# A change to a kernel

A Trainium2 kernel in raw Bass. Each change is traced through the code before it is run; then its result is given, and at the end why.

## The inputs

From the reference program:

~~~python
D_MODEL = 1024
BATCH = 1
SEQ = 256
DEPTH = 1
CHUNK = 64
N_MEM = 256
SB_HEADS = 8
SB_HEAD_DIM = 64
SB_WIDTH = SB_HEADS * SB_HEAD_DIM
SB_BLOCK = 128
CONV_CH = 256
CONV_WIDTH = 31
SSM_CH = 256
SSM_GROUP = 16
SSM_GROUPS = SSM_CH // SSM_GROUP
SSM_STATE = 64
MIX_WIDTH = SB_WIDTH + CONV_CH + SSM_CH
IN_PROJ = 3 * SB_WIDTH + 2 * CONV_CH + SSM_CH
XA_HEADS = 4
XA_HEAD_DIM = D_MODEL // XA_HEADS
XA_WIDTH = XA_HEADS * XA_HEAD_DIM
FFN_HIDDEN = ((int(math.ceil(8 * D_MODEL / 3)) + 255) // 256) * 256
EPS = 1e-6
DEPTH_2 = 2
GRID_W = 64
QBLOCK = 128
NORM_EPS = 1e-6
ROPE_THETA = 10000.0
NEG_INF = -1e30
MLA_HEADS = 8
MLA_Q_RANK = 384
MLA_KV_RANK = 256
MLA_NOPE = 64
MLA_ROPE = 32
MLA_V = 64
DIL_PAIRS = ((128, 1), (512, 4), (2048, 16))
DIL_HALF = 64
DIL_SLOTS = 4
DIL_GROUPS = len(DIL_PAIRS)
DIL_HEADS = DIL_SLOTS * DIL_GROUPS
DIL_HEAD_DIM = 64
GQA_HEADS = 16
GQA_KV_HEADS = 4
GQA_HEAD_DIM = 64
FFN_HIDDEN_2 = -(-8 * D_MODEL // (3 * 256)) * 256
def setup_inputs(seed=0):
    out = dict(first_inputs(seed))
    for name, value in second_inputs(seed + 1).items():
        if name != "x":
            out[name + "_2"] = value
    return out
def setup_inputs(seed=0):
    import zlib
    import numpy as np
    out = dict(_drawn_inputs(seed))
    spreads = {}
    factors = {'norm_mix_g': 2.799,
     'sb_q_norm_g': 8.0,
     'sb_k_norm_g': 8.0,
     'conv_ln_g': 5.487,
     'conv_ln_b': 5.408,
     'ssm_lam_re': 8.0,
     'branch_norm_g': 3.388,
     'norm_xa_g': 8.0,
     'norm_mem_g': 8.0,
     'xa_q_norm_g': 8.0,
     'xa_k_norm_g': 8.0,
     'norm_ffn_g': 4.391,
     'mix_norm_ab_2': 8.0,
     'mla_q_norm_2': 8.0,
     'mla_kv_norm_2': 8.0,
     'mix_norm_c_2': 8.0,
     'gqa_q_norm_2': 8.0,
     'gqa_k_norm_2': 8.0,
     'ffn_norm_2': 3.854,
     'final_norm_2': 2.837}
    for name, (base, spread) in spreads.items():
        noise = np.random.default_rng([zlib.crc32(name.encode()), seed]).standard_normal(out[name].shape)
        drawn = base * np.exp(spread * noise) if base else spread * noise
        out[name] = __import__('jax').numpy.asarray(drawn.astype(out[name].dtype))
    for name, factor in factors.items():
        out[name] = (out[name] * factor).astype(out[name].dtype)
    return out
~~~

## The kernel

This version passes the check below. Parts that the changes do not touch are left out, as marked.

~~~python
import math
from contextlib import ExitStack
import concourse.bass as bass
from concourse import mybir
F32 = mybir.dt.float32
F32R = mybir.dt.float32r
ALU = mybir.AluOpType
ACT = mybir.ActivationFunctionType
AX = mybir.AxisListType
P = 128
T = 256
TT = T // P
# ... lines 13 to 45 left out
        self.bank = {}
# ... lines 47 to 56 left out
    def tile(self, name, idx, engine, ends=None, bank=None):
        self.tile_no[name, idx] = self.tiles
        self.bank_no[name, idx] = len(self.ring)
        self.bank[name, idx] = len(self.ring) % 4 if bank is None else bank
# ... lines 61 to 95 left out
def make_plan():
# ... lines 97 to 151 left out
    p.piece(("gkv", 0))
    p.tile("gk", 0, "dve", None, 0)
    p.tile("gk", 1, "dve", ("gkv", 0), 1)
    for j, (b0, b1) in enumerate(((2, 3), (5, 6), (0, 1), (2, 3))):
        p.piece(("gq", j))
        p.tile("gq", 2 * j, "dve", None, b0)
        p.tile("gq", 2 * j + 1, "dve", ("gq", j), b1)
    p.piece(("gkv", 1))
    p.tile("gv", 0, "act", None, 5)
    p.tile("gv", 1, "act", ("gkv", 1), 6)
# ... lines 162 to 167 left out
def make_stats():
# ... lines 169 to 171 left out
    names += [("norm", 2, 0)]
    names += [("xq", h, 1) for h in range(4)]
    names += [("norm", 3, 0), ("norm", 4, 0), ("lat", 0, 2), ("lat", 1, 1), ("norm", 5, 0), ("norm", 6, 0)]
    names += [("g", j, 1) for j in G_ORDER]
    names += [("norm", 7, 0)]
# ... lines 177 to 229 left out
def build(nc, ins, out, consts, const_at, early_consts):
    plan = make_plan()
    stat_no, group_no = make_stats()
    pieces = plan.pieces
    ctx = ExitStack()
    with ctx:
# ... lines 236 to 239 left out
        bank = [ctx.enter_context(nc.psum_tensor(f"bank{i}", [P, 512], F32)) for i in range(8)]
# ... lines 241 to 249 left out
        ones = sb("ones", [P, P])
# ... lines 251 to 361 left out
        x_sum = sb("x_sum", [P, 512])
# ... lines 363 to 381 left out
        s_hf = sem("normed_ready"); s_hhi = sem("act_hi_ready"); s_h = sem("act_ready")
        s_res = sem("residual_ready")
        s_xsq = sem("x_squares_ready"); s_acc = sem("x_squares_added"); s_xss = sem("x_squares_summed")
        s_xhi = sem("x_hi_ready"); s_xlo = sem("x_lo_ready")
        s_colx = sem("x_rms_columns_out"); s_col = sem("x_rms_columns"); s_den = sem("mean_square_ready")
# ... lines 387 to 420 left out
        LOADS = {"gq": 4, "gqa_wo": 4}
# ... lines 422 to 476 left out
        def stat_release(n):
            name, idx = next(k for k, v in stat_no.items() if v == n)
            if name == "norm":
# ... lines 480 to 484 left out
            if name == "g":
                return ev["dve"], (plan.evac["gq", 2 * idx + 1] if idx < 4 else plan.evac["gk", 1])[1]
# ... lines 487 to 493 left out
        def _(sp):
# ... lines 495 to 503 left out
            PLAIN = {"wk": "xa_wk", "wv": "xa_wv", "w_out": "w_out", "wq": "xa_wq", "xa_wo": "xa_wo",
                     "gkv": "gqa_w_kv_2", "w_out_ab": "w_out_ab_2"}
            def load(name):
# ... lines 507 to 519 left out
                elif kind == "gq":
# ... lines 521 to 595 left out
                at_ = slice(512 * half, 512 * half + 512)
                sp.dma_start(by_token[:, 1, at_], y_tok[:, 1, at_]).then_inc(s_store, 16)
            sp.wait_ge(s_store, 48)
        @block.gpsimd
        def _(pool):
            pool.memset(ones[:], 1.0).then_inc(pool_step, 1)
            pool.memset(negones[:], -1.0).then_inc(pool_step, 1)
            pool.memset(eps[:], EPS).then_inc(pool_step, 1)
            pool.memset(conv_in, 0.0).then_inc(pool_step, 1)
            pool.wait_ge(s_landed[0], 16)
            pool.dma_start(m_tok, ins["mem"][0].rearrange("(t p) d -> p t d", p=P)).then_inc(s_mem, 16)
            for k, n in enumerate(("ssm_b_re", "ssm_b_im")):
                pool.dma_start(b_raw[:, k, :, :], ins[n][0].rearrange("(s g) q h -> (g q) s h", g=2)).then_inc(s_bc, 16)
            for k, n in enumerate(("ssm_c_re", "ssm_c_im")):
                pool.dma_start(c_raw[:, k, :, :], ins[n][0].rearrange("(a g) h q -> (g h) a q", a=2)).then_inc(s_bc, 16)
            pool.dma_start(pw2, ins["conv_pw2_w"][0].rearrange("(c p) n -> p c n", p=P)).then_inc(s_wsmall, 16)
            pool.dma_start(glu, ins["ssm_glu_w"][0].rearrange("(c p) n -> p c n", p=P)).then_inc(s_wsmall, 16)
            pool.wait_ge(s_toksq, 1)
            pool.wait_ge(s_tok[0], 1)
            pool.wait_ge(s_tr, TR_RAW + 4)
            pool.memset(b_nat, 0.0).then_inc(pool_step, 1)
            def add_squares(n):
                at_ = 4 * (n - 2)
                half = (x_sum[:, 0:T], x_sum[:, T:2 * T])
                pool.wait_ge(s_xsq, at_ + 2)
                if n > 2:
                    pool.wait_ge(s_xss, n - 2)
                pool.tensor_tensor(x_sum[:], hf[:, 0, :], hf[:, 1, :], ALU.add).then_inc(s_acc, 1)
                for j in range(2):
                    pool.wait_ge(s_xsq, at_ + 3 + j)
                    pool.wait_ge(s_acc, at_ + 1 + j)
                    pool.tensor_tensor(x_sum[:], x_sum[:], hf[:, j, :], ALU.add).then_inc(s_acc, 1)
                pool.wait_ge(s_acc, at_ + 3)
                pool.tensor_tensor(half[0], half[0], half[1], ALU.add).then_inc(s_acc, 1)
            add_squares(2)
            add_squares(3)
            pool.dma_start(late, consts[:, early_consts:]).then_inc(s_late, 16)
            for n in range(4, 8):
                add_squares(n)
            pool.dma_start(final_gain, ins["final_norm_2"].rearrange("(a n) -> a n", a=1).to_broadcast([P, D])).then_inc(s_gain, 16)
        @block.scalar
        def _(act):
            steps = [0]
            def step(instruction):
                steps[0] += 1
                instruction.then_inc(act_step, 1)
                act.wait_ge(act_step, steps[0])
            def split(g, h):
                landed, free = split_waits(g, h)
                if free is not None:
                    act.wait_ge(tile_done, free)
                act.wait_ge(s_landed[g % SLOTS], landed)
                n = half_words(g)
                act.activation(whi[g % SLOTS][:, h * n:h * n + n], raw[g % SLOTS][:, h * n:h * n + n], ACT.Copy)\
                   .then_inc(s_split_hi, 1)
            def after(name, idx):
                for g, h in plan.ends[name, idx]:
                    if g < len(pieces):
                        split(g, h)
            def tile_in(name, idx):
                act.wait_ge(tile_done, tile_value(name, idx))
                return ring_bank(name, idx)
            def evacuate(name, idx, dst, scale=1.0, rows=P, cols=T, first=0, follow=True):
                b = tile_in(name, idx)
                act.activation(dst, b[first:rows, 0:cols], ACT.Copy, scale=scale).then_inc(ev["act"], 1)
                if follow:
                    after(name, idx)
            def squares(stat, number, src, width):
                n = SQ[stat] + number
                if n >= 2:
                    act.wait_ge(s_ss, n - 1)
                act.activation(sq[:, n % 2, 0:width], src, ACT.Square).then_inc(s_sq, 1)
            def x_high(n, m):
                g_ = NORM_GAIN[n] + m
# ... lines 670 to 676 stand in the diff
                if n in (2, 4, 6):
                    act.activation(x_eps[:], ss, ACT.Copy, scale=EPS / D, bias=EPS * EPS)
                act.activation(r, ss, ACT.Ln, scale=1.0 / D, bias=eps[:, 0:1]).then_inc(s_rms, 1)
                act.wait_ge(s_rms, 2 * k + 1)
                act.activation(x_rms[:], r, ACT.Exp, scale=-0.5).then_inc(s_rms, 1)
            def x_rms_columns(n):
                k = 1 if n == 4 else 2
                act.wait_ge(s_col, k)
                act.activation(x_rms_col[:], bank[3 + 2 * k][:, 0:4].rearrange("p (t k) -> p t k", t=2), ACT.Copy).then_inc(s_colx, 1)
                act.wait_ge(s_colx, k)
            def rms_from(stat, width=T):
                n = stat_no[stat]
                act.wait_ge(s_den, DEN[stat] + 1)
                r = rms[:, n % 2, 0:width]
                act.activation(r, r, ACT.Ln).then_inc(s_rms, 1)
                act.wait_ge(s_rms, 2 * n + 1)
                act.activation(r, r, ACT.Exp, scale=-0.5).then_inc(s_rms, 1)
            def rms_of(stat, src, count, width=T):
                n = stat_no[stat]
                groups = {"branch": 3 if stat[1] == 0 else 1, "lat": 2 if stat[1] == 0 else 1}.get(stat[0], 1)
                act.wait_ge(s_ss, SQ[stat] + groups)
                if n >= 2:
                    release = stat_release(n - 2)
                    act.wait_ge(*release)
                r = rms[:, n % 2, 0:width]
                act.activation(r, src, ACT.Ln, scale=1.0 / count, bias=eps[:, 0:1]).then_inc(s_rms, 1)
                act.wait_ge(s_rms, 2 * n + 1)
                act.activation(r, r, ACT.Exp, scale=-0.5).then_inc(s_rms, 1)
            def token_scale(which, tok, landed):
                for t in range(TT):
                    act.wait_ge(*landed[t])
                    act.activation((rms, v_sb)[t].rearrange("p a n -> p (a n)"), tok[:, t, :], ACT.Square,
                                   accum_out=tok_sums[:, which, t:t + 1]).then_inc(s_toksq, 1)
                act.wait_ge(s_toksq, 2 * which + 2)
                act.activation(tok_scale[:, which, :], tok_sums[:, which, :], ACT.Ln, scale=1.0 / D, bias=eps[:, 0:1])\
                   .then_inc(s_tokln, 1)
                act.wait_ge(s_tokln, which + 1)
                act.activation(tok_scale[:, which, :], tok_scale[:, which, :], ACT.Exp, scale=-0.5).then_inc(s_tokr, 1)
                act.wait_ge(s_tokr, which + 1)
            def normed_high(which, c):
                hi, gain = (act_hi, mem_hi)[which], (mix_gain, col[:, ROW["norm_mem_g"]:ROW["norm_mem_g"] + KC])[which]
                act.wait_ge(s_tr, (TR_X, TR_MEM)[which] + c + 1)
                act.activation(hi[:, c, :], bank[4 + c % 4][:, (c // 4) * T:(c // 4) * T + T], ACT.Copy,
                               scale=gain[:, c:c + 1]).then_inc(s_nhi, 1)
            act.dma_start(rows[0:KC, :], ins["norm_mix_g"].rearrange("a n -> (a n)").rearrange("(r p) -> r p", p=P)).then_inc(s_mix, 16)
            act.dma_start(cst[:, 0:P], consts[:, 0:P]).then_inc(s_ident, 16)
            act.dma_start(cst[:, P:], consts[:, P:early_consts]).then_inc(s_cst, 16)
            act.dma_start(tap_rows[0:62, :], ins["conv_dw_w"][0].rearrange("j (c p) -> (j c) p", p=P)).then_inc(s_rows, 16)
            act.dma_start(log_dt[:], ins["ssm_log_dt"][0:1, :].to_broadcast([P, 16])).then_inc(s_rows, 16)
            act.preload_act_table_set(LN_EXP_TABLES)
            act.wait_ge(pool_step, 4)
            act.wait_ge(s_tr, 1)
            act.activation(mix_gain[:], bank[4][:, 0:KC], ACT.Copy).then_inc(s_trev, 1)
            token_scale(0, x_tok, [(s_x[t], 16) for t in range(TT)])
            act.activation(sq.rearrange("p a n -> p (a n)"), x_tok[:, 1, :], ACT.Copy, scale=tok_scale[:, 0, 1:2])\
               .then_inc(s_tok[1], 1)
            act.wait_ge(s_trev, 1)
            for h in range(2):
                split(0, h)
                for c in range(4 * h, 4 * h + 4):
                    normed_high(0, c)
            for g in range(1, SLOTS):
                split(g, 0)
                split(g, 1)
            def sigmoid(x, dst):
                step(act.activation(dst, x, ACT.Exp, scale=-1.0))
                step(act.activation(dst, dst, ACT.Ln, bias=1.0))
                return act.activation(dst, dst, ACT.Exp, scale=-1.0)
            def coef(k):
                return ssm_col[:, k, :]
            dt_, lrdt, angle, mag, sin_, half_sin = (coef(k) for k in range(6))
            token_scale(1, m_tok, [(s_mem, 16)] * TT)
            act.activation(m_tok[:, 1, :], m_tok[:, 1, :], ACT.Copy, scale=tok_scale[:, 1, 1:2]).then_inc(s_tok[1], 1)
            for i in range(2):
                evacuate("u", i, u[:, i, :])
# ... lines 752 to 1075 left out
            x_rms_columns(4)
# ... lines 1077 to 1115 left out
            ffn_tail(1, 6, lambda: pair_squares("gk", "g", 0, 4, split_last=False))
            x_rms_of(6)
            rms_from(("g", 4), 512)
            after("gk", 1)
            x_rms_columns(6)
            for i in range(1, 5):
                if i > 1:
                    rms_from(("g", G_ORDER[i - 1]), 512)
                pair_squares("gq", "g", 2 * i - 2, G_ORDER[i], split_last=i < 4)
            def gv_out(t):
                evacuate("gv", t, gv[:, t, :], scale=x_rms_col[:, t, 0:1], follow=False)
            def attend_pairs(first, pairs):
                for i in range(pairs + 3):
                    if i == 1:
                        rms_from(("g", G_ORDER[4]), 512)
                        gv_out(0)
                        after("gq", 7)
# ... lines 1133 to 1175 left out
        def _(dve):
# ... lines 1177 to 1196 left out
            def rms_wait(stat):
                dve.wait_ge(s_rms, 2 * stat_no[stat] + 2)
# ... lines 1199 to 1265 left out
            def qk_norm(j):
                rms_wait(("qk", j))
                for k, n in enumerate("qk"):
                    gain = qscale[:, 0:1] if k == 0 else col[:, ROW["sb_k_norm_g"]:ROW["sb_k_norm_g"] + 1]
                    scaled(qkn[:, j, k, :], ring_bank(n, j)[:, 0:T], gain, stat_no["qk", j], k * T)\
# ... lines 1271 to 1386 left out
            def conv_norm():
                rms_wait(("ln", 0))
                for c in range(2):
                    g_ = ROW["conv_ln_g"] + c
                    last = scaled(conv_s[:, c, :], conv_y[:, c, :], col[:, g_:g_ + 1], stat_no["ln", 0])
# ... lines 1392 to 1404 left out
            def branch_scaled(k):
# ... lines 1406 to 1412 left out
                for c in range(2):
                    g_ = ROW["branch_norm_g"] + at_ + c
                    last = scaled(hf[:, k % 2, c * T:c * T + T], src[:, c, :], col[:, g_:g_ + 1], stat_no[stat])
# ... lines 1416 to 1422 left out
            for h in range(4):
# ... lines 1424 to 1430 left out
                for k in range(2):
                    g_ = ROW["xa_k_norm_g"] + k
                    scaled(xkn[:, 2 * h + k, :], ring_bank("xk", 2 * h + k)[:, 0:T], col[:, g_:g_ + 1],
                           stat_no["xk", h]).then_inc(ev["dve"], 1)
# ... lines 1435 to 1479 left out
            def mean_square(stat, src, count, k=1):
                n = stat_no[stat]
# ... lines 1482 to 1489 left out
            def xq_scaled(h):
                rms_wait(("xq", h))
                for k in range(2):
                    scaled(xqn[:, 2 * h + k, :], ring_bank("xq", 2 * h + k)[:, 0:T], qscale[:, 1 + k:2 + k],
                           stat_no["xq", h]).then_inc(ev["dve"], 1)
# ... lines 1495 to 1530 left out
            def feed_forward(f, n):
# ... lines 1532 to 1547 left out
                def chunk(i, first=False, last=False):
# ... lines 1549 to 1551 left out
                    if first:
                        dve.wait_ge(s_rms, 2 * stat_no["norm", n - 1] + 2)
# ... lines 1554 to 1606 left out
            def lat_norm(k):
# ... lines 1608 to 1611 left out
                for c in range(a, b):
                    g_ = ROW["mla_q_norm_2"] + c
                    last = scaled(hf[:, k % 2, (c - a) * T:(c - a) * T + T], lat[:, c, :], col[:, g_:g_ + 1], stat_no[stat])
# ... lines 1615 to 1692 left out
            def g_scaled(i):
                j = G_ORDER[i]
                name = "gq" if j < 4 else "gk"
# ... lines 1696 to 1698 left out
                for k in range(2):
                    scaled(gqn[:, j, k, :], ring_bank(name, n0 + k)[:, 0:T], gain, stat_no["g", j], k * T)\
# ... lines 1701 to 1705 left out
            after("gk", 1)
            for i in range(1, 4):
                g_mean(i)
                after("gq", 2 * i - 1)
                g_scaled(i)
                g_rotate(i - 1)
            def attend_pairs(first, pairs):
# ... lines 1713 to 1719 left out
                for i in range(pairs + 4):
# ... lines 1721 to 1745 left out
                    if i == pairs:
                        after("gq", 7)
# ... lines 1748 to 1759 left out
        def _(pe):
# ... lines 1761 to 1763 left out
                return pe.matmul(dst, w[1], a[0], start=False, stop=stop, **kw)
            def claim(name, idx, piece):
                g = plan.piece_no[piece]
                pe.wait_ge(s_split_lo, max(split_value(g, 0), split_value(g, 1)))
                for tile in reversed(plan.ring[:plan.bank_no[name, idx]]):
                    if plan.bank[tile] == plan.bank[name, idx]:
                        evac_wait(pe, *tile)
                        break
                return ring_bank(name, idx)
            def project(name, idx, piece, c0, act=None, rows=P, cols=P, h_first=None, x_first=None, needs=(), hooks={}):
                b = claim(name, idx, piece)
                kc, _ = piece_shape(piece)
                hi, lo = weights(piece)
                a_hi, a_lo = act or (act_hi, act_lo)
                for k in range(kc):
                    if h_first is not None and k % 2 == 0:
                        pe.wait_ge(s_h, h_first + k // 2 + 1)
                    if x_first is not None:
                        pe.wait_ge(s_xlo, XT[x_first] + k + 1)
                    if k in hooks:
                        hooks[k]()
                    for tile, value in needs:
                        if tile == k:
                            pe.wait_ge(s_olo, value)
                    last = three(b[0:cols, 0:T], (hi[:, k, c0:c0 + cols], lo[:, k, c0:c0 + cols]),
                                 (a_hi[:, k, :], a_lo[:, k, :]), k == 0, k == kc - 1)
                last.then_inc(tile_done, 1)
            def project_abreast(n, tiles):
                views = []
                for name, idx, piece, c0 in tiles:
                    b = claim(name, idx, piece)
                    hi, lo = weights(piece)
                    views.append((b[:, 0:T], hi[:, :, c0:c0 + P], lo[:, :, c0:c0 + P]))
                for k in range(KC):
                    pe.wait_ge(s_xlo, XT[n] + k + 1)
                    for b, hi, lo in views:
                        last = three(b, (hi[:, k, :], lo[:, k, :]), (mem_hi[:, k, :], mem_lo[:, k, :]), k == 0, k == KC - 1)
                        if k == KC - 1:
                            last.then_inc(tile_done, 1)
            def x_rms_columns(n):
                pe.wait_ge(s_rms, 2 * stat_no["norm", n] + 2)
                for t in range(TT):
                    last = plain(bank[5 if n == 4 else 7][:, 2 * t:2 * t + 2], x_rms[0:1, t * P:t * P + P], ones[0:1, 0:2], t == 0, t == 1)
                last.then_inc(s_col, 1)
            def project_tokens(name, idx, piece, t, act=None, h_first=None, hooks={}):
                b = claim(name, idx, piece)
                kc, n = piece_shape(piece)
                hi, lo = weights(piece)
                a_hi, a_lo = act or (act_hi, act_lo)
                for k in range(kc):
                    at_ = slice(t * P, t * P + P)
                    if k in hooks:
                        hooks[k]()
                    pe.matmul(b[:, 0:n], a_hi[:, k, at_], hi[:, k, :], start=k == 0, stop=False)
                    pe.matmul(b[:, 0:n], a_hi[:, k, at_], lo[:, k, :], start=False, stop=False)
                    last = pe.matmul(b[:, 0:n], a_lo[:, k, at_], hi[:, k, :], start=False, stop=k == kc - 1)
                last.then_inc(tile_done, 1)
            def plain(dst, w, a, start=True, stop=True):
                return pe.matmul(dst, w, a, start=start, stop=stop, skip_group_check=True)
            def sum_squares(stat, number, dst, tiles, first, last, matrix=None, claimed=False):
                n = SQ[stat] + number
                pe.wait_ge(s_sq, n + 1)
                k = stat_no[stat]
                if first and number == 0 and k and not claimed:
                    pe.wait_ge(s_rms, 2 * k - 1)
                if matrix is not None:
                    ins_ = plain(dst, matrix, sq[:, n % 2, 0:512], first, last)
                else:
                    for i in range(tiles):
                        ins_ = plain(dst, ones[:], sq[:, n % 2, i * T:i * T + T], first and i == 0, last and i == tiles - 1)
                ins_.then_inc(s_ss, 1)
            def norm_sums(n, number, dst=None):
                sum_squares(("norm", n), number, dst if dst is not None else bank[4][:, 0:T], 2,
                            number == 0, number == 3)
# ... lines 1838 to 1844 stand in the diff
            def token_transposes(tok, which, tiles):
                for t in range(TT):
                    pe.wait_ge(s_tok[t], which + 1)
                for c in tiles:
                    if c >= 4:
                        pe.wait_ge(s_nlo, KC * which + c - 3)
                    for t in range(TT):
                        last = pe.transpose(bank[4 + c % 4][:, (c // 4) * T + t * P:(c // 4) * T + t * P + P],
                                            tok[t][:, c * P:c * P + P], ident)
                    last.then_inc(s_tr, 1)
            pe.wait_ge(s_ident, 16)
            pe.wait_ge(s_mix, 16)
            pe.transpose(bank[4][:, 0:KC], rows[0:KC, :], ident[0:KC, 0:KC]).then_inc(s_tr, 1)
            for t in range(TT):
                pe.wait_ge(s_x[t], 16)
                for c in range(KC):
                    last = pe.transpose(bank[c // 2][:, (c % 2) * T + t * P:(c % 2) * T + t * P + P],
                                        x_tok[:, t, c * P:c * P + P], ident)
                    if t == TT - 1 and c % 2:
                        last.then_inc(s_tr, 1)
            pe.wait_ge(s_trev, 1)
            x_scaled = [x.rearrange("p a n -> p (a n)") for x in (hf, sq)]
            token_transposes(x_scaled, 0, range(4))
            pe.wait_ge(pool_step, 4)
            pe.wait_ge(s_raw, 2)
            for c in range(KC):
                if c % 4 == 0:
                    pe.wait_ge(s_split_lo, split_value(0, c // 4))
                pe.wait_ge(s_nlo, c + 1)
                w = [x[:, c, :] for x in weights(("w_in", "u", 0))]
                for i in range(2):
                    last = three(ring_bank("u", i)[:, 0:T], [x[:, P * i:P * i + P] for x in w],
                                 (act_hi[:, c, :], act_lo[:, c, :]), c == 0, c == KC - 1)
                    if c == KC - 1:
                        last.then_inc(tile_done, 1)
                if c < 4:
                    token_transposes(x_scaled, 0, (c + 4,))
            pe.wait_ge(s_raw, 4)
            pe.wait_ge(s_cst, 16)
            pe.wait_ge(s_rows, 16 * ROW_DMAS)
            pe.transpose(bank[3][:, 0:ROWS], rows[0:ROWS, :], ident[0:ROWS, 0:ROWS])
            pe.transpose(bank[3][:, T:T + 62], tap_rows[0:62, :], ident[0:62, 0:62]).then_inc(s_tr, 1)
            for n in ("cb", "ca"):
                for i in range(2):
                    if (n, i) == ("cb", 1):
                        pe.wait_ge(s_trev, 3)
                    project(n, i, ("w_in", n, 0), P * i)
                token_transposes([m_tok[:, t, :] for t in range(TT)], 1, range(4) if n == "cb" else range(4, KC))
            def ssm_matrices():
                pe.wait_ge(s_bc_nat, 1)
                for k in range(2):
                    for a in range(2):
                        pe.transpose(bank[5][:, (2 * k + a) * P:(2 * k + a) * P + P],
                                     b_nat[:, k, 4 * a:4 * a + 4, :].rearrange("p s c -> p (s c)"), ident)
                        last = pe.transpose(bank[6][:, (2 * k + a) * P:(2 * k + a) * P + P],
                                            c_nat[:, k, a, :, :].rearrange("p g q -> p (g q)"), ident)
                last.then_inc(s_bcT, 1)
            def inputs_of(s):
                a, r = s // 4, slice(32 * (s % 4), 32 * (s % 4) + 32)
                if s == 0:
                    pe.wait_ge(s_bc_ev, 2)
                    evac_wait(pe, "u", 1)
                if s == 1:
                    pe.wait_ge(s_cvp, 1)
                b = bank[bu_bank(s)]
                if s >= 3:
                    pe.wait_ge(s_bu_ev, s)
                for k in range(2):
                    last = plain(b[:, k * T:k * T + T], bT[r, k, a, :], u[r, a, :], k == 0, k == 1)
                last.then_inc(s_bu, 1)
            def outputs_of(q):
                pe.wait_ge(s_state, q + 1)
                if q:
                    pe.wait_ge(s_sbev, (q + 1) // 2)
                if q == 2:
                    pe.wait_ge(s_y, 1)
                for i, (part, pr) in enumerate(((0, 1), (0, 3), (1, 0), (1, 2))):
                    for k in range(2):
                        s = 2 * q + k
                        r = slice(32 * (s % 4), 32 * (s % 4) + 32)
                        last = plain(bank[7][r, T:2 * T], cT[:, part, s, :], prod[pr][:, k, :], i == 0, i == 3)
                last.then_inc(s_yq, 1)
            def conv_taps(c):
# ... lines 1928 to 1930 left out
                for j in range(TAPS):
                    s = j % 2
                    b = conv_banks[s][:, c * T:c * T + T]
                    for i in range(4):
                        r, to = slice(32 * i, 32 * i + 32), 32 * ((i + s) % 4)
                        last = plain(b[to:to + 32, :], conv_diag[r, c, j, :], conv_in[r, c, j:j + T], c == 0 and j < 2, c == 1 and j >= TAPS - 2)
                last.then_inc(s_cv, 1)
            def conv_sum():
                pe.wait_ge(s_cvp, 1)
                plain(conv_banks[0][:], ident2[:, 32:32 + P], conv_part, False, True).then_inc(s_cvs, 1)
# ... lines 1941 to 1958 left out
            def scores_of(h):
# ... lines 1960 to 1967 left out
                plain(b[:, 0:T], k[:, 0:P], q, True, False)
                plain(b[:, T:T + P], k[:, P:T], q[:, P:T], False, False)
                plain(b[:, 0:P], ident, seen, False, False)
                plain(b[:, T:T + P], ident, seen, False, True).then_inc(s_z, 1)
            def sums_of(h):
                b, l = bank[5 + h % 2], zt[:, h % 2, :]
                pe.wait_ge(s_l, h + 1)
                plain(b[:, 0:T], negtri, l[:, 0:T], False, False)
                plain(b[:, P:T], negones[:], l[:, T:T + P], False, False)
                plain(b[:, T:T + P], negtri, l[:, T:T + P], False, True).then_inc(s_incl, 1)
            def values_of(h):
# ... lines 1979 to 1988 left out
                plain(bank[7][r, 0:T], v_sb[:, 0, 64 * h:64 * h + 64], w[:, 0:T], True, False)
                plain(bank[7][r, P:T], v_sb[:, 1, 64 * h:64 * h + 64], w[:, T:T + P], False, True).then_inc(s_sbo, 1)
# ... lines 1991 to 1995 left out
            def gated(m0):
                for m in range(m0, m0 + 2):
                    for k in range(2):
                        last = plain(bank[4][:, (m - m0) * T:(m - m0) * T + T], glu[:, k, m * P:m * P + P], ssm_y[:, k, :],
                                     k == 0, k == 1)
                last.then_inc(s_glu, 1)
            def side_work(h, slot):
                if (h, slot) == (4, SLOT_A):
                    pe.wait_ge(s_cvy, 1)
                    pe.wait_ge(s_rms, 2 * stat_no["xk", 3] + 1)
                    for c in range(2):
                        last = plain(bank[4][:, 0:T], ones[:], conv_y[:, c, :], c == 0, c == 1)
# ... lines 2008 to 2010 left out
                if (h, slot) == (5, SLOT_A):
                    pe.wait_ge(s_wsmall, 32)
                    pe.wait_ge(s_rms, 2 * stat_no["ln", 0] + 1)
                    gated(2)
                if (h, slot) == (5, SLOT_B):
                    pe.wait_ge(s_conv, CONV_OUT)
                    pe.wait_ge(s_ssm_act, 1)
                    for m in range(2):
                        for k in range(2):
                            last = plain(bank[4][:, m * T:m * T + T], pw2[:, k, m * P:m * P + P], conv_s[:, k, :],
# ... lines 2021 to 2033 left out
            for h in range(8):
# ... lines 2035 to 2046 left out
                if h < 3:
                    pe.wait_ge(s_rms, 2 * stat_no["xk", h] + 1)
# ... lines 2049 to 2076 left out
            for h in range(4):
                for k in range(2):
                    project("xq", 2 * h + k, ("wq", h), P * k, XN, x_first=2 if h == k == 0 else None)
                    if h == 0 and k == 1:
                        norm_sum(2)
# ... lines 2082 to 2111 left out
            def cross_scores(h, b):
# ... lines 2113 to 2115 left out
                for l in range(TT):
                    for k in range(2):
                        last = plain(b[:, l * T:l * T + T], xqn[:, 2 * h + k, l * P:l * P + P], xkn[:, 2 * h + k, :],
                                     k == 0, k == 1)
                return last
            def cross_values(h, b, pT):
                if h == 0:
                    evac_wait(pe, "xv", 7)
                for d in range(2):
                    for m in range(TT):
                        last = plain(b[:, d * T:d * T + T], xv[:, m, 256 * h + P * d:256 * h + P * d + P], pT[:, m, :],
# ... lines 2127 to 2132 left out
            def feed_forward(f, n, before):
# ... lines 2134 to 2136 left out
                def hidden(i, j, value, first=False):
# ... lines 2138 to 2143 left out
                    for g in range(2):
                        for k in range(KC):
# ... lines 2146 to 2152 left out
                            if first and j == 0 and g == 1 and k == 3:
                                norm_sum(n)
# ... lines 2155 to 2168 left out
                def output_tokens(j, value, hidden_value, end=False):
# ... lines 2170 to 2172 left out
                    for t in range(TT):
                        for half in range(2):
                            b, of, to = bank[4 + 2 * t + half], slice(t * P, t * P + P), slice(512 * half, 512 * half + 512)
                            plain(b[:], hid_hi[:, j, of], w[0][:, to], False, False)
                            plain(b[:], hid_hi[:, j, of], w[1][:, to], False, False)
                            last = plain(b[:], hid_lo[:, j, of], w[0][:, to], False, end)
# ... lines 2179 to 2182 left out
                def x_by_tokens():
                    pe.wait_ge(s_rms, 2 * stat_no["norm", n] + 1)
                    for c in range(KC):
                        for t in range(TT):
                            at_ = slice((c % 4) * P, (c % 4) * P + P)
                            plain(bank[4 + 2 * t + c // 4][:, at_], xT[:, c, t * P:t * P + P], ident, c % 4 == 0, False)
# ... lines 2189 to 2224 left out
            project_abreast(4, [("lat", i, ("ab", "lat", i // 2), P * (i % 2)) for i in range(4)])
            norm_sum(4)
# ... lines 2227 to 2230 left out
            for n in ("dq", "dk"):
                for i in range(6):
# ... lines 2233 to 2235 left out
                    if (n, i) == ("dq", 1):
                        x_rms_columns(4)
            for i in range(6):
                project_tokens("dv", i, ("ab", "dv", i // 2), i % 2, XN)
            def swapped(n, x, rw, k):
# ... lines 2241 to 2246 left out
                plain(dst, m, x).then_inc(s_rot, 1)
# ... lines 2248 to 2257 left out
                    mla_swapped((3, 6).index(h))
            for h in range(8):
                project("mk", h, ("ukv", 0), P * h, (act_hi[:, 3:5, :], act_lo[:, 3:5, :]))
                if h in (1, 5):
                    mla_swapped(2 + (1, 5).index(h))
            def mla_scores(h, b):
                pe.wait_ge(s_rd, h // 2 + 2)
                if h == 0:
                    pe.wait_ge(s_rq, 1)
                if h < 2:
                    evac_wait(pe, "mk", 6 + h)
                if h == 3:
                    evac_wait(pe, "mv", 1)
                for l in range(TT):
                    last = plain(b[:, l * T:l * T + T], mqT[0:96, h, l * P:l * P + P], mkT[0:96, h, :])
                return last
            for h in range(2):
                mla_scores(h, score_bank(4 + h)).then_inc(s_score, 1)
            for t in range(TT):
                b = claim("mv", t, ("ukv", 0))
                ws = [w.rearrange("p c (h n) -> p c h n", h=8)[:, :, :, 64:128] for w in weights(("ukv", 0))]
                at_ = slice(t * P, t * P + P)
                for k in range(2):
                    for i, (a, w) in enumerate(((act_hi, ws[0]), (act_hi, ws[1]), (act_lo, ws[0]))):
                        last = pe.matmul(b[:].rearrange("p (h n) -> p h n", h=8), a[:, 3 + k, at_], w[:, k, :, :],
                                         start=k == 0 and i == 0, stop=k == 1 and i == 2)
                last.then_inc(tile_done, 1)
            def mla_values(h, b, pT):
                r = slice(64 * (h % 2), 64 * (h % 2) + 64)
                for m in range(TT):
                    last = plain(b[r, 0:T], mv[:, m, 64 * h:64 * h + 64], pT[:, m, :], m == 0, m == 1)
                return last
            def dil_scores(s):
                r = slice(64 * (s % 2), 64 * (s % 2) + 64)
                for g in range(3):
                    if s:
                        pe.wait_ge(s_dbias, 3 * s - 2 + g)
                    elif g == 2:
                        pe.wait_ge(s_exp, 11)
                    c = 2 * g + s // 2
                    for l in range(TT):
                        last = plain(bank[DIL_BANKS[g]][:, l * T:l * T + T], dq[r, c, l * P:l * P + P], dk[r, c, :])
                    last.then_inc(s_dscore, 1)
            attend(4, 8, mla_scores, mla_values, probs, probsT, lambda i: (4 + i // 2, i % 2 == 0), 2, 2,
                   lambda: dil_scores(0))
            for s in range(4):
                r = slice(64 * (s % 2), 64 * (s % 2) + 64)
                if s < 3:
                    dil_scores(s + 1)
                pe.wait_ge(s_dp, 2 * s + 2)
                for g in range(3):
                    n = 3 * s + g
                    if n >= 2:
                        pe.wait_ge(s_dpte, n - 1)
                    for l in range(TT):
                        for m in range(TT):
                            last = pe.transpose(bank[3 + n % 2][:, m * T + l * P:m * T + l * P + P],
                                                dprobs2[:, s % 2, l, g * T + m * P:g * T + m * P + P], ident)
                    last.then_inc(s_dpt, 1)
                if s == 0:
                    pe.wait_ge(s_olo, OHI[7])
                for g in range(3):
                    pe.wait_ge(s_dpte, 3 * s + g + 1)
                    for m in range(TT):
                        head = 4 * g + s
                        last = plain(bank[5 + s // 2][r, 0:T], dv[:, m, 64 * head:64 * head + 64], dprobsT[:, g, m, :],
                                     g == 0 and m == 0, g == 2 and m == 1)
                last.then_inc(s_do, 1)
            residual_projection("w_out_ab", 5, ((0, OHI["dil", 0]), (5, OHI["dil", 1])))
            feed_forward(1, 5, "w_out_ab")
            def g_swapped(i):
                j = G_ORDER[i]
                evac_wait(pe, *(("gq", 2 * j + 1) if j < 4 else ("gk", 1)))
                if i == 0:
                    pe.wait_ge(s_colx, 2)
# ... lines 2333 to 2344 stand in the diff
                    evac_wait(pe, "gq", 5 + 2 * tile)
                pe.wait_ge(s_rd, 5 + G_ORDER.index(tile // 2) + 1)
                for l in range(TT):
                    for half in range(2):
                        r = slice(64 * half, 64 * half + 64)
                        last = plain(b[half][:, l * T:l * T + T], gqn[r, tile // 2, tile % 2, l * P:l * P + P],
                                     gqn[r, 4, tile // 4, :])
                        if l == TT - 1:
                            last.then_inc(s_score, 1)
            def gqa_values(tile, b, pT):
                for m in range(TT):
                    for half in range(2):
                        kv = 2 * (tile // 4) + half
                        last = plain(b[64 * half:64 * half + 64, 0:T], gv[:, m, 64 * kv:64 * kv + 64], pT[half][:, m, :],
                                     m == 0, m == 1)
                        if m == TT - 1:
                            last.then_inc(s_o, 1)
            def attend_pairs(first, pairs):
                for i in range(1, pairs + 3):
                    if i < pairs:
                        a = first + 2 * i
                        if i >= 2:
                            pe.wait_ge(s_exp, a - 2)
                        gqa_scores(i, (score_bank(a), score_bank(a + 1)))
                    if 2 <= i < pairs + 2:
                        a = first + 2 * (i - 2)
                        if i == 2:
                            g_swapped(4)
                            evac_wait(pe, "gv", 1)
                        pe.wait_ge(s_p, a + 2)
                        for half in range(2):
                            if i >= 3:
                                pe.wait_ge(s_pte, a + half - 1)
                            for l in range(TT):
                                for m in range(TT):
                                    last = pe.transpose(bank[4 + half][:, m * T + l * P:m * T + l * P + P],
                                                        gprobs[:, (a + half) % 4, l, m * P:m * P + P], ident)
                            last.then_inc(s_pt, 1)
                    if i >= 3:
                        c = i - 3
                        a = first + 2 * c
                        pe.wait_ge(s_pte, a + 2)
                        if c == 1:
                            pe.wait_ge(s_turn, 1)
                        if c >= 2:
                            pe.wait_ge(s_olo, OHI[8 + c - 2])
                        gqa_values(c, bank[6 + c % 2], (gprobsT[:, a % 4, :, :], gprobsT[:, (a + 1) % 4, :, :]))
            gqa_scores(0, (score_bank(12), score_bank(13)))
            project_tokens("gv", 0, ("gkv", 1), 0, XN, hooks={4: lambda: g_sum(4)})
            project_tokens("gv", 1, ("gkv", 1), 1, XN, hooks={2: lambda: g_swapped(3)})
            attend_pairs(12, 8)
            residual_projection("gqa_wo", 7, ((0, OHI[14]), (7, OHI[15])))
            feed_forward(2, 7, "gqa_wo")
_INS = [
    "x", "mem", "norm_mix_g", "w_in", "sb_q_norm_g", "sb_k_norm_g", "conv_dw_w", "conv_dw_b", "conv_ln_g",
    "conv_ln_b", "conv_pw2_w", "ssm_lam_re", "ssm_lam_im", "ssm_log_dt", "ssm_b_re", "ssm_b_im", "ssm_c_re",
    "ssm_c_im", "ssm_d", "ssm_glu_w", "branch_norm_g", "w_out", "norm_xa_g", "norm_mem_g", "xa_wq", "xa_wk",
    "xa_wv", "xa_q_norm_g", "xa_k_norm_g", "xa_wo", "norm_ffn_g", "ffn_w_in", "ffn_w_out", "mix_norm_ab_2",
    "w_in_ab_2", "mla_q_norm_2", "mla_kv_norm_2", "mla_w_uq_2", "mla_w_ukv_2", "w_out_ab_2", "mix_norm_c_2",
    "gqa_w_q_2", "gqa_w_kv_2", "gqa_q_norm_2", "gqa_k_norm_2", "gqa_w_o_2", "ffn_norm_2", "ffn_w_in_2",
    "ffn_w_out_2", "final_norm_2",
]
def make_program(nc, shapes):
    table, const_at, early = constant_table()
    ins = {n: nc.dram_tensor(f"in_{n}_dram", shapes[n], F32, kind="ExternalInput").ap() for n in _INS}
    consts = nc.dram_tensor("consts_dram", table.shape, F32, kind="ExternalInput").ap()
    out = nc.dram_tensor("out_0_dram", (1, T, D), F32, kind="ExternalOutput").ap()
    build(nc, ins, out, consts, const_at, early)
    return table
def kernel(**inputs):
    import numpy as _np
    import concourse.bacc as _bacc
    from concourse.bass_utils import run_bass_kernel_spmd as _run
    nc = _bacc.Bacc("TRN2", target_bir_lowering=False, num_devices=1)
    arrays = {f"in_{n}_dram": _np.ascontiguousarray(inputs[n]) for n in _INS}
# ... lines 2420 to 2423 left out
~~~

## The check

Each version is built for the chip and then run in the instruction-level simulator with its race detector on. The run must end, and the outputs must be finite and agree with the reference within bounds. A version can fail by a data race, a semaphore race, a deadlock, NaN or inf, wrong values, a read of memory that it has not written, or a refusal by the build. The simulator fills memory that was never written with NaN and refuses most reads of bytes that still belong to an earlier tile.

## Change 1, to the kernel above

~~~diff
--- before.py
+++ after.py
@@ -670,7 +670,7 @@
                 act.wait_ge(s_res, XT[n] + m + 1)
                 act.activation(mem_hi[:, m, :], xT[:, m, :], ACT.Copy, scale=col[:, g_:g_ + 1]).then_inc(s_xhi, 1)
             def x_rms_of(n):
-                k, ss = stat_no["norm", n], bank[5 if n == 6 else 4][:, 0:T]
+                k, ss = stat_no["norm", n], bank[7 if n == 6 else 4][:, 0:T]
                 act.wait_ge(s_xss, n - 1)
                 act.wait_ge(*stat_release(k - 2))
                 r = rms[:, k % 2, 0:T]
@@ -1838,7 +1838,7 @@
             def norm_sum(n):
                 pe.wait_ge(s_acc, 4 * (n - 2) + 4)
                 pe.wait_ge(s_rms, 2 * stat_no["norm", n] - 1)
-                plain(bank[5 if n == 6 else 4][:, 0:T], ones[:], x_sum[:, 0:T]).then_inc(s_xss, 1)
+                plain(bank[7 if n == 6 else 4][:, 0:T], ones[:], x_sum[:, 0:T]).then_inc(s_xss, 1)
             def keep_clock(count, b=7):
                 for _ in range(count):
                     plain(bank[b][:, 0:P], ones[:], ones[:])
@@ -2333,12 +2333,12 @@
                 swapped(5 + i, gqn[:, j, :, :].rearrange("p k t -> p (k t)"), P, 2)
             def g_sum(i):
                 sum_squares(("g", G_ORDER[i]), 0, bank[4][:], 2, True, True, blocks, claimed=i == 0)
-            project_abreast(6, [("gk", k, ("gkv", 0), P * k) for k in range(2)])
-            GQ_HOOKS = ({4: lambda: g_sum(0), 6: lambda: norm_sum(6)}, {4: lambda: x_rms_columns(6)},
-                        {4: lambda: g_sum(1)}, {4: lambda: g_swapped(0)},
-                        {4: lambda: g_sum(2)}, {4: lambda: g_swapped(1)},
-                        {4: lambda: g_sum(3)}, {4: lambda: g_swapped(2)})
-            for n in range(8):
+            project_abreast(6, [("gk", k, ("gkv", 0), P * k) for k in range(2)]
+                            + [("gq", k, ("gq", 0), P * k) for k in range(2)])
+            GQ_HOOKS = {2: {4: lambda: g_sum(0), 6: lambda: norm_sum(6)}, 3: {4: lambda: x_rms_columns(6)},
+                        4: {2: lambda: g_sum(1), 5: lambda: g_swapped(0)}, 5: {4: lambda: g_sum(2)},
+                        6: {2: lambda: g_swapped(1), 5: lambda: g_sum(3)}, 7: {4: lambda: g_swapped(2)}}
+            for n in range(2, 8):
                 project("gq", n, ("gq", n // 2), P * (n % 2), XN, hooks=GQ_HOOKS[n])
             def gqa_scores(tile, b):
                 if tile < 2:
~~~

### Trace

1. The hunks in order.
 - ACT `x_rms_of`: the norm 6 sum is read from bank 7 instead of bank 5, columns 0:T.
 - PE `norm_sum`: the norm 6 sum is written to bank 7.
 - PE projections: `project_abreast(6, ...)` grows from gk0, gk1 to gk0, gk1, gq0, gq1. The serial loop runs n = 2..7. The hooks become a dict: n=2 g_sum(0), norm_sum(6); n=3 x_rms_columns(6); n=4 g_sum(1), g_swapped(0); n=5 g_sum(2); n=6 g_swapped(1), g_sum(3); n=7 g_swapped(2).

2. Banks of the abreast group. The plan gives gk0 bank 0, gk1 bank 1, and j=0 gives gq0 bank 2 and gq1 bank 3. These are four distinct banks, so four open accumulation groups never clear each other's bits. `claim` for gq0 and gq1 still searches the ring backwards and waits for the evacuation of the last earlier ring tile in banks 2 and 3. The four-wide form is already used by `project_abreast(4, ...)` for lat.

3. Count of `tile_done`. At k=7 the increments come in the order gk0, gk1, gq0, gq1. That is the plan's order, so `tile_value` still holds. The count per tile stays at one, and n=2..7 add the other six. gq0 and gq1 are each produced once.

4. Operands. `weights(("gq", 0))` sliced at 0 and 128 matches the old `P * (n % 2)`. Abreast uses mem_hi and mem_lo; the old call passed `XN`, whose definition is left out. `s_xlo` is awaited for every k, so each activation chunk is present. After the group all eight chunks are ready for n=2.

5. Why is the norm 6 sum moved? gq2 has bank 5, and norm_sum(6) now fires inside n=2 at k=6. A `start=True` sum in bank 5 would clear gq2's bits. In bank 7 it cannot.

6. Who else uses bank 7? ffn 1's output probably lies in the upper banks. The norm_sum waits `s_acc` >= 4*4+4 = 20, which follows all squares of the new x. PE also passed `s_xlo` for all chunks, which follows `s_res`. The earlier contents are thus read before the write. g_sum uses bank 4. `keep_clock` defaults to bank 7, but neither `project` nor any printed hook calls it.

7. Sum against columns in bank 7. `x_rms_columns(6)` writes columns 0:4 of bank 7 with start, in n=3. It first waits `s_rms` >= 2*stat_no+2, the Exp of norm 6. That Exp waits for the Ln, which read the bank. The x_eps Copy also reads the bank, before the Ln on ACT; that queue is strict FIFO. The Trainium skill's PSUM page asks that engines be kept apart by bank and quadrant, and this wait does that. ACT then reads the columns after `s_col` 2.

8. Columns against rotation. `g_swapped(0)` waits `s_colx` 2, which suggests that it writes bank 7. It is now at n=4, k=5, after n=3's columns. ACT's `x_rms_columns(6)` raises s_colx without needing n=4. This is closed by `pe.wait_ge(s_colx, 2)`.

9. Deadlock question: the claim for n=2 now stands before g_sum(0) and norm_sum(6). It needs both splits of piece gq1. ACT runs gk squares, then `x_rms_of(6)`, `rms_from(("g", 4), 512)`, and only then `after("gk", 1)`. If that `after` splits gq1, PE would wait for ACT and ACT for PE. With gkv0 as piece G, gq1 is G+2. The initial `for g in range(1, SLOTS)` shows that the end of piece g feeds g+SLOTS. Piece gq1 hangs on gk1 only if SLOTS is 2. With 3 or more, it hangs on the last ffn piece or an earlier one, whose splits would come in the ffn tail. The value of SLOTS and the tail are left out. The relaxed placing of `after("gk", 1)` behind two statistics would stall two slots badly, so three or more is likelier, though not shown.

10. Claim of n=2, bank 5, and n=3, bank 6: no new ring user stands before them; the previous tiles are those of the passing plan.

11. First trips with SLOTS = 3. At n=2, g_sum(0) needs gk squares only. norm_sum(6) needs s_acc 20 and the previous stat's Ln. ACT then does x_rms, and rms_from(g4) after DVE's mean. At n=3, x_rms_columns needs the Exp: satisfied. At n=4, piece gq2 is split by `after("gk", 1)` on ACT and DVE, and bank 0 needs gk0 scaled. Both follow from g_sum(0) and norm_sum(6), already issued. ACT's wait for s_col comes after that split and is met at n=3.

12. Middle trips. At n=4, k=2, g_sum(1) needs the squares of gq0 and gq1, long done, and g4's Ln. g_swapped(0) at k=5 needs gk1 scaled: satisfied. At n=5 bank 1 needs gk1, and g_sum(2) needs the squares of gq2 and gq3 and the Ln of g_sum(1)'s statistic, started by ACT at i=2.

13. At n=6, the claim needs piece gq3. DVE splits it in i=1 by `after("gq", 1)`, after `g_mean(1)`, which g_sum(1) fed. Bank 2 needs gq0, from `g_scaled(1)` if G_ORDER[1] is 0. Neither needs anything of n=6. g_swapped(1) at k=2 needs that pair scaled and its bank free from `g_rotate(0)`, fed by n=4. g_sum(3) at k=5 needs the squares of gq4 and gq5. ACT does these in i=3 after `rms_from` of the statistic summed at n=5. No cycle forms.

14. Does the order at n=6 trap DVE? Its order is g_mean(2), after, g_scaled(2), g_rotate(1), then g_mean(3). g_rotate(1) needs g_swapped(1), which now precedes g_sum(3) on PE, as before. At n=7, g_swapped(2) needs g_scaled(3), fed by g_sum(3). The later hooks, g_sum(4) and g_swapped(3) in gv, are unchanged.

15. Semaphore counts: s_ss, s_xss, s_rot and s_col each keep their number and order of increments: g_sum 0..3, swapped 0..2, one norm sum. All six keys 2..7 exist in the dict, so `GQ_HOOKS[n]` builds.

16. Weighing. No race or wrong bank appears. The riskiest new access is norm 6's sum in bank 7, closed by `s_acc` 20 before it and the `s_rms` wait before the columns. The remaining risk is a deadlock at n=2's claim if the slots number two. The forecast is a pass.

Verdict before the run: it passes the check (chance of passing: 77 in 100).

### Result

The version passed the check. It also gave the right result on a Trainium2 chip.

## Why change 1 passed

A near version failed with a data race:

~~~text
PsumBankConflict: PSUM bank conflict (core 0): Activation READ(bank5) and the earlier PE WRITE(bank5) both use PSUM bank 5, partitions 0-31, and nothing orders them: the earlier instruction is PE instruction #5524 and engine Activation is only synchronized with PE instructions through #5520.
Prior Instruction I-8610 :  PE Matmult out=[dt.float32@bank5_set:[[512, 128], [1, 256]]] in=[dt.float32r@mem_pair_set+1792:[[4096, 128], [1, 256]], dt.float32r@whi2_set+1792:[[2048, 128], [1, 128]]] start_tensor_calc=False stop_tensor_calc=False tile_size=(128, 128) tile_position=(0, 0) 
[cut]
~~~

From that version to this one:

~~~diff
--- before.py
+++ after.py
@@ -671,5 +671,5 @@
                 act.activation(mem_hi[:, m, :], xT[:, m, :], ACT.Copy, scale=col[:, g_:g_ + 1]).then_inc(s_xhi, 1)
             def x_rms_of(n):
-                k, ss = stat_no["norm", n], bank[5 if n == 6 else 4][:, 0:T]
+                k, ss = stat_no["norm", n], bank[7 if n == 6 else 4][:, 0:T]
                 act.wait_ge(s_xss, n - 1)
                 act.wait_ge(*stat_release(k - 2))
@@ -1839,5 +1839,5 @@
                 pe.wait_ge(s_acc, 4 * (n - 2) + 4)
                 pe.wait_ge(s_rms, 2 * stat_no["norm", n] - 1)
-                plain(bank[5 if n == 6 else 4][:, 0:T], ones[:], x_sum[:, 0:T]).then_inc(s_xss, 1)
+                plain(bank[7 if n == 6 else 4][:, 0:T], ones[:], x_sum[:, 0:T]).then_inc(s_xss, 1)
             def keep_clock(count, b=7):
                 for _ in range(count):
~~~

The riskiest place is where norm 6's sum is held while ACT reads it. `norm_sum(6)` now runs at k=6 of n=2, and the plan puts gq2 in bank 5. Both bank lines name bank 7, so PE's gq2 matmuls and ACT's Copy and Ln use different banks.

The near version kept `bank[5 if n == 6 else 4]`. Its blamed PE write has `whi2_set+1792` and 128 columns, which is chunk k=7, and 1792 = 7·256. It fits the first matmul of gq2's last chunk. ACT's read is likely one of the two in `x_rms_of(6)`. Its `act.wait_ge(s_xss, n - 1)` covers PE only up to the sum, and the later matmuls are unordered with it. The sum's start would also overwrite gq2's partial result.

The kernel before the change had bank 5 too. There the sum ran in n=0 (gq0, bank 2), and `x_rms_columns(6)` in n=1 waited for norm 6's Exp before gq2 touched bank 5.

In bank 7 the next printed PE writer is `x_rms_columns(6)`, behind that same `s_rms` wait. The deciding rule is the PSUM page's: two engines on one bank and quadrant must be ordered. The message reports that rule broken.

The trace in hindsight. Two details are false, and neither changes the verdict. Step 14 says that `g_swapped(2)` needs `g_scaled(3)`; it takes `j = G_ORDER[i]` and waits for that pair's own evacuation, which is `g_scaled(2)`. Step 12 calls the squares of gq0 and gq1 "long done" at n=4; ACT issues them only after its `x_rms_columns(6)`, whose `s_col` wait is met by n=3. Steps 5 and 7 decided it. Step 5 moves the sum off gq2's bank but gives only the cleared bits as the reason. It leaves out ACT's unordered read, the conflict the near run reported. Step 7 supplies the matching order for bank 7. The s_acc value recounts to 4·(6−2)+4 = 20.

Steps 6 and 8 rested on left-out lines for bank 7's earlier and later users; step 9 guessed SLOTS. The message's `whi2_set` shows at least three slots, and the pass settles the deadlock doubt for this build.

To carry over. When a PE hook moves into another projection, compare its PSUM bank with that projection's bank, and check that the other engine's read of the hook's result is ordered against the matmuls that follow the hook, beyond the hook's own increment.
